# A change to a kernel

A Trainium2 kernel in raw Bass. Each change is traced through the code before it is run; then its result is given, and at the end why.

## The inputs

From the reference program:

~~~python
D_MODEL = 1024
BATCH = 1
SEQ = 512
DEPTH = 2
N_A_LAYERS = DEPTH // 2
N_B_LAYERS = DEPTH - N_A_LAYERS
LRU_WIDTH = D_MODEL * 3 // 2
LRU_BLOCKS = 16
LRU_BLOCK_W = LRU_WIDTH // LRU_BLOCKS
CONV_WIDTH = 4
LRU_C = 8.0
N_Q_HEADS = 16
N_KV_HEADS = 2
GROUP = N_Q_HEADS // N_KV_HEADS
HEAD_DIM = 64
ATT_WIDTH = N_Q_HEADS * HEAD_DIM
WINDOW = 128
BLOCK = 128
EPS = 1e-6
DEPTH_2 = 1
H_NSA = 4
H_DIL = 6
H_SB = 6
DIL_PAIRS = ((128, 1), (512, 4), (2048, 16))
N_DIL_GROUPS = len(DIL_PAIRS)
H_PER_DIL = H_DIL // N_DIL_GROUPS
CMP_LEN = 32
CMP_STRIDE = 16
CMP_HIDDEN = 128
SEL_BLOCK = 64
SEL_TOPK = 16
WIN_NSA = 512
Q_BLOCK = 128
D_FF = 4 * D_MODEL
N_SOFTMAX_HEADS = H_NSA + H_DIL
RMS_EPS = 1e-6
NEG_INF = -1e30
FORCE_BONUS = 1e4
NSA_Q_W = H_NSA * HEAD_DIM
NSA_KV_W = 6 * HEAD_DIM
NSA_GATE_W = 3 * H_NSA
DIL_W = 3 * H_DIL * HEAD_DIM
SB_W = 3 * H_SB * HEAD_DIM
D_PROJ = NSA_Q_W + NSA_KV_W + NSA_GATE_W + DIL_W + SB_W
D_CAT = (H_NSA + H_PER_DIL + H_SB) * HEAD_DIM
def setup_inputs(seed=0):
    out = dict(first_inputs(seed))
    for name, value in second_inputs(seed + 1).items():
        if name != "x":
            out[name + "_2"] = value
    return out
def setup_inputs(seed=0):
    import zlib
    import numpy as np
    out = dict(_drawn_inputs(seed))
    spreads = {}
    factors = {'a_norm_g': 4.885,
     'a_gate_r_b': 8.0,
     'a_gate_i_b': 8.0,
     'kv_norm_g': 8.0,
     'k_norm_g': 8.0,
     'b_norm_g': 8.0,
     'q_norm_g': 8.0,
     'sinks': 27.627,
     'norm_mix_2': 18.774,
     'norm_mlp_2': 27.88,
     'qk_gain_nsa_2': 40.587,
     'qk_gain_dil_2': 53.004,
     'cmp_pe_2': 24.816}
    for name, (base, spread) in spreads.items():
        noise = np.random.default_rng([zlib.crc32(name.encode()), seed]).standard_normal(out[name].shape)
        drawn = base * np.exp(spread * noise) if base else spread * noise
        out[name] = jnp.asarray(drawn.astype(out[name].dtype))
    for name, factor in factors.items():
        out[name] = (out[name] * factor).astype(out[name].dtype)
    return out
~~~

## The kernel

This version passes the check below. Parts that the changes do not touch are left out, as marked.

~~~python
from contextlib import ExitStack
import numpy as np
import concourse.bass as bass
from concourse import mybir
F32 = mybir.dt.float32
F32R = mybir.dt.float32r
ALU = mybir.AluOpType
ACT = mybir.ActivationFunctionType
AX = mybir.AxisListType
P = 128
D = 1024
S = 512
KD = D // P
TB = S // P
R = 1536
RT = R // P
NG = 4
HD = 64
EPS = 1e-6
BIG = 1e30
UNIT = 1024
RING = 4
GATE_TILES = [(0, 0), (1, 0), (0, 1), (1, 1), (2, 1), (1, 2), (2, 2)]
# ... lines 24 to 29 left out
U_GB = U_Q1 + 4
U_BOUT = U_GB + 6
# ... lines 32 to 42 left out
U_MLP = U_OUT2 + 8
MLP_CHUNKS = 4
UNITS = U_MLP + 16 * MLP_CHUNKS
NRG = 9
PC = {}
# ... lines 48 to 52 left out
NPAR = _at
A_P = 0
A_QRAW, A_SQH = 0, 2048
A_QT, A_KT, A_VS, A_SG = 4096, 8192, 9216, 9728
A_OT, A_BIAS, A_TAB = 13824, 14848, 16128
# ... lines 58 to 64 stand in the diff
A_ST, A_TMPO = A_BIAS + 512, A_BIAS + 1024
# ... lines 66 to 77 stand in the diff
def plan():
    seg1 = [("wout", m, "X") for m in range(8)] + [("kv", t, "A") for t in range(4)] + [("ssq", 1, "N")]
    seg1 += [("gate", 0, "D"), ("gate", 1, "D"), ("rstd", 1, "B")] + [("q0", t, "A") for t in range(4)]
# ... lines 81 to 87 left out
    bank, free, before = {}, {}, {}
# ... lines 89 to 106 left out
def attention_one():
    batches = [dict(kind="swa", head=h, pair=h // 2, half=h % 2, last=h % 2 == 1,
                    turn=h // 2) for h in range(16)]
    groups = [dict(b=h, n=n, w=[128 if n == 0 else 256]) for h in range(16) for n in range(TB)]
    return batches, groups
def attention_two():
    def nsa(p):
        return [dict(kind=kind, head=2 * p + h, x=x, pair=p, half=h, last=(h == 1 and x == 0))
                for h in range(2) for x, kind in ((1, "sel"), (2, "win"), (0, "cmp"))]
    def stick(p):
        return [dict(kind="stick", head=2 * p + h, pair=3 + p, half=h, last=h == 1) for h in range(2)]
    dil = [dict(kind="dil", head=h, pair=2, half=h, last=h == 1) for h in range(2)]
    batches = nsa(0) + stick(0) + nsa(1) + stick(1) + stick(2) + dil
    groups = []
    turn = 0
    for b, batch in enumerate(batches):
        batch["turn"] = turn
        turn += batch["last"]
# ... lines 125 to 134 left out
        kind = batches[g["b"]]["kind"]
# ... lines 136 to 143 left out
def two_block_kernel(nc, x_d, weights_d, params_d, tables_d, swa_d, ident_d, out_d):
    BANK, FREE, BEFORE = plan()
    ctx = ExitStack()
    with ctx:
        def sb(name, shape, dt=F32):
            return ctx.enter_context(nc.sbuf_tensor(name, shape, dt))
        def sem(name):
            return ctx.enter_context(nc.semaphore(name))
# ... lines 152 to 155 left out
        yh = sb("yh", [P, RT, S], F32R)
        yl = sb("yl", [P, RT, S], F32R)
        xh = sb("xh", [P, KD, S], F32R)
        xl = sb("xl", [P, KD, S], F32R)
        arena = sb("arena", [P, A_END])
        par = sb("par", [P, NPAR])
        ident = sb("ident", [P, P])
        ones = sb("ones", [P, P])
        rstd = sb("rstd", [P, S])
# ... lines 165 to 175 left out
        kcT = sb("kcT", [P, 32])
        vc = sb("vc", [P, HD])
        skc = sb("skc", [P, 1])
        B = [ctx.enter_context(nc.psum_tensor(f"bank{i}", [P, 512], F32)) for i in range(8)]
        def ar(at, *shape):
            n = int(np.prod(shape))
            v = arena[:, at:at + n]
            if len(shape) == 2:
                v = v.rearrange("p (a b) -> p a b", a=shape[0])
            if len(shape) == 3:
                v = v.rearrange("p (a b c) -> p a b c", a=shape[0], b=shape[1])
            return v
# ... lines 188 to 194 left out
        loaded = [sem(f"raw_loaded{i}") for i in range(RING)]
        held = sem("unit_held")
# ... lines 197 to 205 stand in the diff
        diag_ready = sem("diag_ready")
        rstd_ready = sem("rstd_ready")
        xh_ready = sem("xh_ready")
# ... lines 209 to 214 stand in the diff
        var_ready, var_root, y_ready = sem("var_ready"), sem("var_root"), sem("y_ready")
        pe_misc = sem("pe_misc")
        evac_a, evac_d = sem("evac_act"), sem("evac_dve")
        heads_raw = sem("heads_raw")
        heads_summed = sem("heads_summed")
# ... lines 220 to 224 left out
        cmp_ready = sem("cmp_ready")
        up_read, up_sq, ff_ready = sem("up_read"), sem("up_squared"), sem("ff_ready")
        down_read = sem("down_read")
        stored = sem("stored")
        FREESEM = {"A": evac_a, "D": evac_d, "X": x_new, "N": ssq_read, "B": rstd_ready}
# ... lines 230 to 236 stand in the diff
        misc = [0]
# ... lines 238 to 265 left out
        done[("G3", 3)] = (units_done, U_G3 + 4)
# ... lines 267 to 284 stand in the diff
            with sp_.Fori(1, UNITS // RING) as lap:
                for j in range(RING):
# ... lines 287 to 294 left out
        def _(pool):
            pool.memset(hold[:], 0.0).then_inc(held, 1)
            pool.wait_ge(held, 1)
            def split(u, j, lap, first):
                pool.wait_ge(loaded[j], 16 * lap + 16)
                if not first:
                    pool.wait_ge(units_done, u - RING + 1)
                pool.tensor_tensor(hold[:], hold[:], hold[:], ALU.add).then_inc(held, 1)
# ... lines 303 to 315 stand in the diff
        kT2 = ar(A_KT, 2, S)
# ... lines 317 to 321 left out
        bias = ar(A_BIAS, 1280)
        tabs = ar(A_TAB, NTAB)
        LOOK = 3
        def make_attention(a):
            batches, groups = attention_one() if a == 1 else attention_two()
            items = ITEMS1 if a == 1 else ITEMS2
            width, slots = (256, 6) if a == 1 else (512, 4)
            with_chunks(groups, batches, 2 if a == 1 else 4)
            probs = ar(A_P, 4, width)
# ... lines 331 to 343 stand in the diff
            def probs_of(i):
                g = groups[i]
                if batches[g["b"]]["kind"] == "dil":
                    return ar(A_P + (2048, 2432, 3200, 0)[g["n"]], sum(g["w"]))
                return probs[:, i % 4, :]
            def scores_ap(g, k):
                b, n = batches[g["b"]], g["n"]
                h, w, kind = b["head"], g["w"][k], b["kind"]
# ... lines 352 to 379 left out
            def pe_part(pe, item):
                def scores(i):
# ... lines 382 to 385 left out
                    if g["n"] == 0 and kind == "cmp":
                        pe.wait_ge(evac_a, FREE[("kcT", 0)][1])
                    if g["n"] == 0 and kind == "dil":
                        pe.wait_ge(evac_d, FREE[("dT", 5)][1])
# ... lines 390 to 399 stand in the diff
                    pe.wait_ge(s["probs"], i + 1)
                    col0 = probs_of(i)
                    for c, blocks in g["chunks"]:
                        if c >= 2:
                            pe.wait_ge(s[("pt_even", "pt_odd")[c % 2]], c // 2)
                        for j, (_, col, _, K) in enumerate(blocks):
                            mm = pe.transpose(B[3 + c % 2][0:K, j * P:(j + 1) * P], col0[:, col:col + K], ident[:])
                        mm.then_inc(s["pt_ready"], 1)
                def values(i):
                    g = groups[i]
                    b = g["b"]
                    if g["n"] == 0 and b >= 2:
                        pe.wait_ge(s["fin"], b - 1)
                    if g["n"] == 0 and batches[b]["kind"] in ("stick", "dil"):
                        pe.wait_ge(evac_a, FREE[("G4" if batches[b]["kind"] == "stick" else "G3", 3)][1])
                    first, total = True, sum(len(bl) for _, bl in g["chunks"])
                    for c, blocks in g["chunks"]:
                        pe.wait_ge(s[("pt_even", "pt_odd")[c % 2]], c // 2 + 1)
                        for j, (s_, _, kb, K) in enumerate(blocks):
                            total -= 1
                            mm = pe.matmul(B[5 + b % 2][:, g["n"] * HD:(g["n"] + 1) * HD],
                                           pt[0:K, c % slots, j * P:(j + 1) * P], value_ap(g, s_, kb, K),
                                           start=first, stop=total == 0)
                            first = False
                    mm.then_inc(s["o_done"], 1)
                def pair_turn(p):
                    pe.wait_ge(s["fin"], groups[pairs[p]]["b"] + 1)
                    if before7[("pair", p)]:
                        pe.wait_ge(*before7[("pair", p)])
# ... lines 429 to 443 stand in the diff
                        item(items[i])
            def act_part(act, item):
                def soft1(i):
                    g = groups[i]
# ... lines 448 to 461 stand in the diff
                                           bias=negm[:, g["b"] % 4, n:n + 1],
                                           accum_out=rsum[:, g["b"] % 4, n, k:k + 1])
                        col += w
                    e.then_inc(s["probs"], 1)
                    if b["kind"] == "swa" and n == TB - 1:
                        if g["b"] >= 2:
                            act.wait_ge(s["fin"], g["b"] - 1)
                        act.activation(esink[:, g["b"] % 2, :], negm[:, g["b"] % 4, :], ACT.Exp, scale=1.0,
                                       bias=par[:, PC["sinks"] + b["head"]:PC["sinks"] + b["head"] + 1])\
                           .then_inc(s["esum"], 1)
                def soft2(i):
# ... lines 473 to 486 stand in the diff
                        soft2(i + LOOK - 1)
                    if 0 <= i < ng:
# ... lines 489 to 498 left out
            def pt_copy(eng, c, blocks, copy):
                eng.wait_ge(s["pt_ready"], c + 1)
# ... lines 501 to 503 left out
                copy(pt[0:K, c % slots, 0:n], B[3 + c % 2][0:K, 0:n]).then_inc(s[("pt_even", "pt_odd")[c % 2]], 1)
            def stick_count(i):
                return sum(1 for g in groups[:i] if batches[g["b"]]["kind"] == "stick")
            def dve_part(dve, link, item):
                def make_bias(b):
                    kind, h = b["kind"], b["head"]
                    if kind == "swa":
                        parts = [(A_SWA - A_TAB, 256, float(np.exp2(np.float32(-8.0 * (h + 1) / 16))))]
                    elif kind == "cmp":
                        parts = [(T_CMP, 128, slope10(6 + h))]
                    elif kind in ("sel", "win"):
                        parts = [(T_DC, 512, slope10(6 + h))]
                    else:
                        parts = [(T_D0, 256, slope10(h)), (T_D1, 512, slope10(2 + h)), (T_D2, 512, slope10(4 + h))]
                    at = 0
                    for t, w, slope in parts:
                        last = dve.tensor_scalar(bias[:, at:at + w], ar(A_TAB + t, w), -slope, None, ALU.mult)
                        at += w
                    link(last)
                def mask1(i):
                    g = groups[i]
                    b, n = batches[g["b"]], g["n"]
# ... lines 526 to 531 stand in the diff
                    col = at = 0
                    for k, w in enumerate(g["w"]):
# ... lines 534 to 547 stand in the diff
                            tw = 256 if (kind == "swa" or (kind == "dil" and k == 0)) else 512
                            bb = bias[:, at + tw - w:at + tw]
                            at += tw
                        final = k == len(g["w"]) - 1
                        out_m = negm[:, g["b"] % 4, n:n + 1] if final else mtmp[:, k:k + 1]
                        if k > 0:
                            init = mtmp[:, k - 1:k]
                        elif kind == "swa":
                            init = nsink[:, b["head"]:b["head"] + 1]
# ... lines 557 to 564 stand in the diff
                    if batches[g["b"]]["kind"] != "stick":
# ... lines 566 to 579 stand in the diff
                    kind, p = b["kind"], b["turn"]
                    if p >= 2 and not b["half"]:
                        dve.wait_ge(s["pairT"], p - 1)
                    o = B[5 + bi % 2][:, 0:TB * HD].rearrange("p (n d) -> p n d", n=TB)
                    dst = otok[:, p % 2, :, HD * b["half"]:HD * b["half"] + HD]
                    rs = rsum[:, bi % 4, :, 0]
                    if kind == "swa":
                        dve.wait_ge(s["esum"], bi + 1)
                        link(dve.tensor_tensor(den[:], rs, esink[:, bi % 2, :], ALU.add))
                    elif kind == "dil":
                        link(dve.tensor_reduce(den[:], rsum[:, bi % 4, :, :], AX.X, ALU.add))
                    elif kind != "stick":
                        link(dve.tensor_scalar(den[:], rs, 1e-30, None, ALU.max))
                    if kind != "stick":
                        link(dve.reciprocal(den[:], den[:]))
                    if kind in ("cmp", "sel", "win"):
                        link(dve.tensor_tensor(den[:], den[:], gates[:, :, 3 * b["head"] + b["x"]], ALU.mult))
                    dve.wait_ge(s["o_done"], TB * (bi + 1))
                    if kind == "stick":
                        dve.tensor_copy(dst, o).then_inc(s["fin"], 1)
                        return
                    scale = den[:].unsqueeze(2).to_broadcast([P, TB, HD])
                    if kind in ("win", "cmp"):
                        link(dve.tensor_tensor(tmpo[:], o, scale, ALU.mult))
                        dve.tensor_tensor(dst, dst, tmpo[:], ALU.add).then_inc(s["fin"], 1)
                    else:
                        dve.tensor_tensor(dst, o, scale, ALU.mult).then_inc(s["fin"], 1)
                    dve.wait_ge(s["fin"], bi + 1)
                def pair_out(p):
# ... lines 609 to 638 stand in the diff
        nsink = sb("nsink", [P, 16])
        ATT1, ATT2 = make_attention(1), make_attention(2)
        @block.tensor
        def _(pe):
# ... lines 643 to 648 left out
            def feature_major(u, j, out, ah, al, n=KD, ready=None):
                pe.wait_ge(split_done, u + 1)
                for k in range(n):
                    if ready:
                        pe.wait_ge(ready[0], ready[1] + ready[2] * k)
                    mm = three(out, tile(wh, j, k), tile(wl, j, k), ah[:, k, :], al[:, k, :], k == 0, k == n - 1)
                mm.then_inc(units_done, 1)
# ... lines 656 to 659 left out
            def token_major(u0, units, width, name, ah, al, ready=None):
                per = KD // units
                for u in range(u0, u0 + units):
                    pe.wait_ge(split_done, u + 1)
                    for kk in range(per):
# ... lines 665 to 668 left out
                        for t in range(TB):
# ... lines 670 to 672 left out
                            mm = three(B[BANK[(name, t)]][:, 0:width], ah[:, k, ts], al[:, k, ts],
                                       wh[:, u % RING, cols], wl[:, u % RING, cols], k == 0, k == KD - 1)
                    mm.then_inc(units_done, 1)
            def gate_tile(j):
                u = done[("gate", j)][1] - 1
                if j < 4:
                    free(("gate", j))
# ... lines 680 to 705 stand in the diff
                            pe.wait_ge(sig_done, 6 * g)
# ... lines 707 to 710 left out
                for r in range(2):
                    pe.wait_ge(split_done, 8 * g + 7 + r)
                    for n, (ki, o) in enumerate(GATE_TILES):
                        bank = (6 + 3 * r + o) % 8
                        first = n == 0 or GATE_TILES[n - 1][1] != o
                        if first:
                            if bank < 3:
                                pe.wait_ge(xb_evac, 3 * g + bank + 1)
                            elif bank == 3:
# ... lines 720 to 725 stand in the diff
            rg_group(0, False)
            with pe.Fori(1, NG) as g:
                rg_group(g, True)
            pe.wait_ge(sig_done, 6 * NG)
# ... lines 730 to 846 left out
            def item(key):
# ... lines 848 to 855 left out
                else:
                    for t in range(TB):
                        src = (r1 if j < 3 else r2)[:, t, (j % 3) * P:(j % 3 + 1) * P]
                        mm = pe.transpose(B[7][:, t * P:(t + 1) * P], src, ident[:])
# ... lines 860 to 865 stand in the diff
                u = U_OUT2 + m
                feature_major(u, u % RING, B[m][:], yh, yl, n=6)
            def mlp_chunk(c, first, later):
# ... lines 869 to 890 stand in the diff
            with pe.Fori(1, MLP_CHUNKS) as c:
                mlp_chunk(c, False, True)
        @block.scalar
        def _(act):
# ... lines 895 to 901 left out
            def high_and_square(q, k, ready):
                act.wait_ge(*ready)
                act.activation(xh[:, k, :], x[:, k, :], ACT.Copy, scale=gain(NORM_UNITS[q], k)).then_inc(xh_ready, 1)
                act.activation(ar(A_P, KD, S)[:, k, :], x[:, k, :], ACT.Square).then_inc(sq_ready, 1)
# ... lines 906 to 916 stand in the diff
            xc, gt, rr, ii, aa, th = rg
            def rg_group(g, later):
                if later:
                    act.wait_ge(y_ready, g)
# ... lines 921 to 1042 left out
        def _(dve):
# ... lines 1044 to 1046 left out
            def link(ins):
                steps[0] += 1
                ins.then_inc(dve_step, 1)
                dve.wait_ge(dve_step, base[0] + steps[0])
# ... lines 1051 to 1061 left out
            def low_part(k, dh, dl, name, high_count):
# ... lines 1063 to 1068 stand in the diff
                dve.wait_ge(ssq_read, q + 1)
                rsqrt(P, TB, rx[:]).then_inc(rx_ready, 1)
                dve.wait_ge(rx_ready, q + 1)
                diag = ar(A_BIAS, TB, P)
                for t in range(TB):
                    d_ = dve.tensor_scalar(diag[:, t, :], ident[:], rx[:, t:t + 1], None, ALU.mult)
                d_.then_inc(diag_ready, 1)
# ... lines 1076 to 1088 stand in the diff
            dve.tensor_scalar(nsink[:], par[:, PC["sinks"]:PC["sinks"] + 16], -1.0, None, ALU.mult)
# ... lines 1090 to 1156 left out
            dve.wait_ge(y_ready, NG)
            for m in range(KD):
                wait_done(dve, ("wout", m))
                dve.tensor_tensor(x[:, m, :], B[m][:], x[:, m, :], ALU.add).then_inc(x_new, 1)
# ... lines 1161 to 1166 stand in the diff
                link(dve.tensor_tensor(rx2[:], rx[:], rx[:], ALU.mult))
# ... lines 1168 to 1211 left out
            for m in range(KD):
                wait_done(dve, ("bout", m))
# ... lines 1214 to 1219 stand in the diff
            def sum_heads(name, at, count):
# ... lines 1221 to 1229 left out
            dve.tensor_tensor(ct, B[BANK[("F", 0)]][:], rstd[:], ALU.mult).then_inc(evac_d, 1)
# ... lines 1231 to 1256 left out
                dve.scalar_tensor_tensor(out=st, in0=B[BANK[("F", j)]][:], scalar=HD ** -0.5 if j < 4 else 1.0,
                                         in1=rstd[:], op0=ALU.mult, op1=ALU.mult).then_inc(evac_d, 1)
# ... lines 1259 to 1277 left out
                    dve.scalar_tensor_tensor(out=xl[:, j, :], in0=B[7][:], scalar=hsc[:, 2:3] if j < 3 else gain("dil", 1),
                                             in1=xh[:, j, :], op0=ALU.mult, op1=ALU.subtract).then_inc(evac_d, 1)
            dve.wait_ge(evac_a, FREE[("nT", 3)][1])
            ATT2[2](dve, link, item)
            for m in range(KD):
                wait_done(dve, ("out2", m))
# ... lines 1284 to 1289 stand in the diff
            def mlp_chunk(c, first):
                def relu(i):
# ... lines 1292 to 1298 stand in the diff
                    dve.tensor_tensor(yl[:, i, :], sq2[:, i % 2, :], yh[:, i, :], ALU.subtract).then_inc(ff_ready, 1)
# ... lines 1300 to 1308 left out
def _tables():
    FAR = 1e33
    i = np.arange(P)[:, None]
    def dist(cols, first, ok):
        d = (first + i - np.arange(cols)[None, :]).astype(np.float64)
        return np.where(ok(d), d, FAR)
    t = np.zeros((P, NTAB), np.float32)
    t[:, T_D0:T_D0 + 256] = dist(256, 128, lambda d: (d >= 0) & (d <= 128))
# ... lines 1317 to 1323 stand in the diff
            t[:, T_CMP + 32 * n + w] = np.where((d >= 0) & (w < 31), d, FAR)
# ... lines 1325 to 1359 left out
    sq, sk, sv = np.split(w[:, 652 + 1152:], 3, axis=1)
# ... lines 1361 to 1367 left out
    up = _feature_units(a["w_up_2"][0])
# ... lines 1369 to 1397 left out
~~~

## The check

Each version is built for the chip and then run in the instruction-level simulator with its race detector on. The run must end, and the outputs must be finite and agree with the reference within bounds. A version can fail by a data race, a semaphore race, a deadlock, NaN or inf, wrong values, a read of memory that it has not written, or a refusal by the build. The simulator fills memory that was never written with NaN and refuses most reads of bytes that still belong to an earlier tile.

## Change 1, to the kernel above

~~~diff
--- before.py
+++ after.py
@@ -58,7 +58,7 @@
 A_SWA = A_BIAS + 768
 A_HID, A_KCR, A_KCD = A_BIAS + 1024, A_BIAS + 1088, A_BIAS + 1152
 A_RG = A_OT
-A_END = A_TAB + 2432
+A_END = A_TAB + 2048
 A_PT1, A_PT2 = 1024, 5120
 A_R0, A_R1, A_R2, A_SQG, A_CT, A_RAW = 0, 2048, 3584, 5120, 6656, 7168
 A_LT = 7168
@@ -66,12 +66,13 @@
 A_HIDT = A_BIAS + 512
 A_QRAW1 = A_SG + 2048
 A_TANH = 2560
+A_YT = (3584, A_BIAS + 256)
 A_VD, A_VST, A_VN, A_QN, A_KN = 8192, 9728, 11264, 11776, 12800
-T_D0, T_D1, T_D2, T_DC, T_STK, T_CMP = 0, 256, 768, 1280, 1792, 2304
-NTAB = 2432
+T_D0, T_D1, T_D2, T_DC, T_STK, T_CMP = 0, 256, 768, 1280, 1792, 1920
+NTAB = 2048
 ITEMS1 = {-2: ("gate", 4), 12: ("gate", 5), 26: ("gate", 6), 42: ("gate", 7)}
 ITEMS2 = {-2: ("G4", 0), 2: ("kcT", 0), 5: ("G4", 1), 10: ("G4", 2), 15: ("G4", 3), 22: ("F", 2), 25: ("F", 5),
-          30: ("G3", 0), 35: ("G3", 1), 40: ("G3", 2), 45: ("G3", 3), 50: ("F", 3), 54: ("F", 6),
+          30: ("G3", 0), 36: ("G3", 1), 40: ("G3", 2), 45: ("G3", 3), 50: ("F", 3), 54: ("F", 6),
           60: ("dT", 0), 61: ("dT", 1), 62: ("dT", 2), 63: ("dT", 3), 64: ("dT", 4), 65: ("dT", 5)}
 EVAC = {"gate": "D", "G4": "A", "kcT": "A", "F": "D", "G3": "A", "dT": "D"}
 F_UNIT = {0: U_F0, 1: U_FA, 4: U_FA + 1, 2: U_FB, 5: U_FB + 1, 3: U_FC, 6: U_FC + 1}
@@ -197,9 +198,11 @@
         high_done = sem("high_done")
         split_done = sem("split_done")
         units_done = sem("units_done")
-        in_x, in_par, in_tab = sem("in_x"), sem("in_par"), sem("in_tab")
+        in_x = [sem(f"in_x{i}") for i in range(4)]
+        in_par, in_ident, in_tab = sem("in_par"), sem("in_ident"), sem("in_tab")
         ones_set = sem("ones_set")
         sq_ready = sem("sq_ready")
+        sq_added = sem("sq_added")
         ssq_read = sem("ssq_read")
         root_ask, root_done = sem("root_ask"), sem("root_done")
         rx_ready = sem("rx_ready")
@@ -209,6 +212,7 @@
         xl_ready = sem("xl_ready")
         x_new = sem("x_new")
         dve_step = sem("dve_step")
+        pair_high = sem("pair_high")
         rg_high = sem("rg_high")
         xb_evac, gate_evac, xc_ready = sem("xb_evac"), sem("gate_evac"), sem("xc_ready")
         sig_done, decay_done = sem("sig_done"), sem("decay_done")
@@ -230,7 +234,7 @@
         att = {}
         for a in (1, 2):
             att[a] = {n: sem(f"{n}{a}") for n in (
-                "scores", "strip_read", "masked", "soft1", "soft2", "probs", "pt_ready", "pt_even", "pt_odd",
+                "scores", "read0_", "read1_", "read2_", "soft1", "probs", "pt_ready", "pt_even", "pt_odd",
                 "o_done", "fin", "pairT", "pair_done", "esum")}
         block = ctx.enter_context(nc.Block())
         done = {}
@@ -267,18 +271,23 @@
         done[("G4", 3)] = (units_done, U_G4 + 4)
         def wait_done(eng, key):
             eng.wait_ge(*done[key])
+        def up_bank(i, first):
+            return B[(0, 1, 2, 3, 6, 7, 0, 1)[i] if first else i % 4][:]
         NORM_UNITS = {0: "g_a", 1: "g_b", 2: "g_mix", 3: "g_mlp"}
         @block.sync
         def _(sp_):
-            sp_.dma_start(x[:], x_d).then_inc(in_x, 16)
             def load(j, ahead, u):
                 if ahead is not None:
                     sp_.wait_ge(split_done, ahead)
                 sp_.dma_start(raw[:, j, :], weights_d[u].rearrange("a p n -> (a p) n")).then_inc(loaded[j], 16)
+            sp_.dma_start(par[:], params_d).then_inc(in_par, 16)
             load(0, None, bass.ds(0, 1))
-            sp_.dma_start(par[:], params_d).then_inc(in_par, 16)
-            sp_.dma_start(ident[:], ident_d).then_inc(in_par, 16)
-            for j in range(1, RING):
+            for i in range(4):
+                sp_.dma_start(x[:, 2 * i:2 * i + 2, :], x_d[:, 2 * i:2 * i + 2, :]).then_inc(in_x[i], 16)
+                if i == 1:
+                    load(1, None, bass.ds(1, 1))
+            sp_.dma_start(ident[:], ident_d).then_inc(in_ident, 16)
+            for j in range(2, RING):
                 load(j, None, bass.ds(j, 1))
             sp_.dma_start(ar(A_TAB, NTAB), tables_d).then_inc(in_tab, 16)
             sp_.dma_start(ar(A_SWA, 256), swa_d).then_inc(in_tab, 16)
@@ -303,13 +312,35 @@
                 pool.tensor_scalar(wh[:, j, :], raw[:, j, :], 1.0, 1.0, ALU.mult, ALU.mult).then_inc(high_done, 1)
                 pool.wait_ge(high_done, u + 1)
                 pool.tensor_tensor(wl[:, j, :], raw[:, j, :], wh[:, j, :], ALU.subtract).then_inc(split_done, 1)
-            for j in range(RING):
-                split(j, j, 0, True)
-            with pool.Fori(1, UNITS // RING) as lap:
-                for j in range(RING):
-                    split(RING * lap + j, j, lap, False)
-            for u in range(UNITS // RING * RING, UNITS):
-                split(u, u % RING, u // RING, False)
+            def split_units(first, end):
+                u = first
+                while u < end and (u % RING or u < RING):
+                    split(u, u % RING, u // RING, u < RING)
+                    u += 1
+                if (end - u) // RING > 0:
+                    with pool.Fori(u // RING, end // RING) as lap:
+                        for j in range(RING):
+                            split(RING * lap + j, j, lap, False)
+                for u in range(max(u, end // RING * RING), end):
+                    split(u, u % RING, u // RING, False)
+            def split_pair(p):
+                yt = ar(A_YT[p % 2], 512)
+                pool.wait_ge(att[1]["pair_done"], p + 1)
+                pool.tensor_scalar(yh[:, p, :], yt, 1.0, 1.0, ALU.mult, ALU.mult).then_inc(pair_high, 1)
+                pool.wait_ge(pair_high, p + 1)
+                pool.tensor_tensor(yl[:, p, :], yt, yh[:, p, :], ALU.subtract).then_inc(y_ready, 1)
+            assert U_GB + 6 == U_BOUT and len(ITEMS1) == 4
+            done_pairs = 0
+            last = 0
+            for n, step in enumerate(sorted(ITEMS1)):
+                while 8 * done_pairs + 7 + 4 < step:
+                    split_pair(done_pairs)
+                    done_pairs += 1
+                split_units(last, U_BOUT + n + 1)
+                last = U_BOUT + n + 1
+            for p in range(done_pairs, 8):
+                split_pair(p)
+            split_units(last, UNITS)
         def head_rows(h):
             return slice(HD * (h % 2), HD * (h % 2) + HD)
         qT = ar(A_QT, 8, S)
@@ -331,13 +362,17 @@
             pt = ar(A_PT1, 6, 256) if a == 1 else ar(A_PT2, 4, 512)
             lterm = ar(A_LT, 2, 512)
             th = ar(A_TANH, 2, 512)
+            V_LAG = 2 if a == 1 else 1
+            FIN_LAG, TURN_LAG, OUT_LAG = V_LAG + 1, 4, 5
+            def strip_read(st):
+                return s[f"read{st % 3}_"], st // 3 + 1
             s = att[a]
             ng = len(groups)
             pairs = [i for i, g in enumerate(groups) if g["n"] == TB - 1 and batches[g["b"]]["last"]]
             before7, last7 = {}, None
-            for i in range(-LOOK - 1, ng + 3):
-                if i - 3 in pairs:
-                    p = pairs.index(i - 3)
+            for i in range(-LOOK - 1, ng + OUT_LAG):
+                if i - TURN_LAG in pairs:
+                    p = pairs.index(i - TURN_LAG)
                     before7[("pair", p)], last7 = last7, (s["pair_done"], p + 1)
                 if i in items:
                     before7[items[i]], last7 = last7, (FREESEM[EVAC[items[i][0]]], FREE[items[i]][1])
@@ -390,10 +425,12 @@
                     for k, w in enumerate(g["w"]):
                         st = g["strip0"] + k
                         if st >= 3:
-                            pe.wait_ge(s["strip_read"], st - 2)
+                            pe.wait_ge(*strip_read(st - 3))
                         terms = scores_ap(g, k)
                         for t, (q, kk) in enumerate(terms):
                             mm = pe.matmul(B[st % 3][:, 0:w], q, kk, start=t == 0, stop=t == len(terms) - 1)
+                            if kind == "stick" and t == 0:
+                                pe.matmul(B[st % 3][:, w - P:w], ident[:], ar(A_TAB + T_STK, P), start=False, stop=False)
                         mm.then_inc(s["scores"], 1)
                 def turn(i):
                     g = groups[i]
@@ -429,15 +466,15 @@
                     for t in range(TB):
                         mm = pe.transpose(B[7][:, t * P:(t + 1) * P], otok[:, p % 2, t, :], ident[:])
                     mm.then_inc(s["pairT"], 1)
-                for i in range(-LOOK - 1, ng + 3):
+                for i in range(-LOOK - 1, ng + OUT_LAG):
                     if 0 <= i + LOOK + 1 < ng:
                         scores(i + LOOK + 1)
                     if 0 <= i < ng:
                         turn(i)
-                    if 0 <= i - 1 < ng:
-                        values(i - 1)
-                    if i - 3 in pairs:
-                        pair_turn(pairs.index(i - 3))
+                    if 0 <= i - V_LAG < ng:
+                        values(i - V_LAG)
+                    if i - TURN_LAG in pairs:
+                        pair_turn(pairs.index(i - TURN_LAG))
                     if i in items:
                         if before7[items[i]]:
                             pe.wait_ge(*before7[items[i]])
@@ -448,14 +485,19 @@
                     b, n = batches[g["b"]], g["n"]
                     pr = probs_of(i)
                     if b["kind"] == "stick":
-                        act.wait_ge(s["masked"], stick_count(i) + 1)
-                        w = g["w"][0]
-                        lt = lterm[:, i % 2, 0:w]
-                        act.activation(lt, lt, ACT.Exp).then_inc(s["soft1"], 1)
-                        act.wait_ge(s["soft1"], stick_count(i) * 2 + 1)
+                        st, w = g["strip0"], g["w"][0]
+                        lt, n3 = lterm[:, i % 2, 0:w], 3 * stick_count(i)
+                        act.wait_ge(s["scores"], st + 1)
+                        if n3 >= 6:
+                            act.wait_ge(*strip_read(st - 2))
+                        act.activation(lt, B[st % 3][:, 0:w], ACT.Abs).then_inc(s["soft1"], 1)
+                        act.wait_ge(s["soft1"], n3 + 1)
+                        act.activation(lt, lt, ACT.Exp, scale=-1.0).then_inc(s["soft1"], 1)
+                        act.wait_ge(s["soft1"], n3 + 2)
                         act.activation(lt, lt, ACT.Ln, bias=1.0).then_inc(s["soft1"], 1)
                         return
-                    act.wait_ge(s["strip_read"], g["strip0"] + len(g["w"]))
+                    for st in range(g["strip0"], g["strip0"] + len(g["w"])):
+                        act.wait_ge(*strip_read(st))
                     col = 0
                     for k, w in enumerate(g["w"]):
                         e = act.activation(pr[:, col:col + w], pr[:, col:col + w], ACT.Exp, scale=-1.0,
@@ -473,14 +515,14 @@
                     g = groups[i]
                     if batches[g["b"]]["kind"] != "stick":
                         return
-                    act.wait_ge(s["soft2"], stick_count(i) + 1)
+                    act.wait_ge(*strip_read(g["strip0"]))
                     pr = probs_of(i)[:, 0:g["w"][0]]
                     act.activation(pr, pr, ACT.Exp).then_inc(s["probs"], 1)
                 def copy_out(i):
                     for c, blocks in groups[i]["chunks"]:
-                        if c % 2 == 1:
+                        if c % 2 == 1 or a == 1:
                             pt_copy(act, c, blocks, lambda o, i_: act.activation(o, i_, ACT.Copy))
-                for i in range(-LOOK, ng + 3):
+                for i in range(-LOOK, ng + OUT_LAG):
                     if 0 <= i + LOOK < ng:
                         soft1(i + LOOK)
                     if 0 <= i + LOOK - 1 < ng:
@@ -526,6 +568,8 @@
                     kind = b["kind"]
                     if n == 0 and kind not in ("stick", "win"):
                         make_bias(b)
+                    if kind == "stick":
+                        return
                     if i >= 4:
                         dve.wait_ge(s["pt_ready"], groups[i - 4]["chunks"][-1][0] + 1)
                     pr = probs_of(i)
@@ -534,14 +578,6 @@
                         st = g["strip0"] + k
                         dve.wait_ge(s["scores"], st + 1)
                         z = B[st % 3][:, 0:w]
-                        if kind == "stick":
-                            dve.tensor_tensor(pr[:, 0:w], z, tabs[:, T_STK + 512 - w:T_STK + 512], ALU.add)\
-                               .then_inc(s["strip_read"], 1)
-                            dve.wait_ge(s["strip_read"], st + 1)
-                            dve.scalar_tensor_tensor(out=lterm[:, i % 2, 0:w], in0=pr[:, 0:w], scalar=-1.0,
-                                                     in1=pr[:, 0:w], op0=ALU.mult, op1=ALU.min)\
-                               .then_inc(s["masked"], 1)
-                            return
                         if kind == "cmp":
                             bb = bias[:, 32 * n:32 * n + 32]
                         else:
@@ -557,8 +593,8 @@
                         else:
                             init = 1e29 if kind == "cmp" else BIG
                         dve.tensor_tensor_reduce(pr[:, col:col + w], z, bb, -1.0, init, ALU.add, ALU.min, out_m)\
-                           .then_inc(s["strip_read"], 1)
-                        dve.wait_ge(s["strip_read"], st + 1)
+                           .then_inc(strip_read(st)[0], 1)
+                        dve.wait_ge(*strip_read(st))
                         col += w
                 def mask2(i):
                     g = groups[i]
@@ -566,14 +602,17 @@
                         return
                     w = g["w"][0]
                     lt, pr = lterm[:, i % 2, 0:w], probs_of(i)[:, 0:w]
-                    dve.wait_ge(s["soft1"], 2 * stick_count(i) + 2)
-                    link(dve.scalar_tensor_tensor(out=lt, in0=pr, scalar=0.0, in1=lt, op0=ALU.max, op1=ALU.add))
+                    z = B[g["strip0"] % 3][:, 0:w]
+                    dve.wait_ge(s["soft1"], 3 * stick_count(i) + 3)
+                    link(dve.scalar_tensor_tensor(out=lt, in0=z, scalar=0.0, in1=lt, op0=ALU.max, op1=ALU.add))
                     link(dve.tensor_tensor_scan(lt[:, ::-1], ones[:, 0:1].to_broadcast([P, w]), lt[:, ::-1],
                                                 0.0, ALU.mult, ALU.add))
-                    dve.tensor_tensor(pr, pr, lt, ALU.subtract).then_inc(s["soft2"], 1)
+                    if i >= 4:
+                        dve.wait_ge(s["pt_ready"], groups[i - 4]["chunks"][-1][0] + 1)
+                    dve.tensor_tensor(pr, z, lt, ALU.subtract).then_inc(strip_read(g["strip0"])[0], 1)
                 def copy_out(i):
                     for c, blocks in groups[i]["chunks"]:
-                        if c % 2 == 0:
+                        if c % 2 == 0 and a == 2:
                             pt_copy(dve, c, blocks, dve.tensor_copy)
                 def finish(bi):
                     b = batches[bi]
@@ -609,30 +648,29 @@
                     dve.wait_ge(s["pairT"], p + 1)
                     to = batches[groups[pairs[p]]["b"]]["pair"]
                     if a == 1:
-                        yt = ar(A_BIAS + 256, 512)
+                        yt = ar(A_YT[p % 2], 512)
                         dve.wait_ge(tanh_done, p + 1)
+                        if p >= 2:
+                            dve.wait_ge(y_ready, NG + p - 1)
                         link(dve.scalar_tensor_tensor(out=yt, in0=th[:, p % 2, :], scalar=1.0, in1=sg[:, p, :],
                                                       op0=ALU.add, op1=ALU.mult))
                         dve.tensor_tensor(yt, B[7][:], yt, ALU.mult).then_inc(s["pair_done"], 1)
-                        dve.wait_ge(s["pair_done"], p + 1)
-                        link(dve.tensor_copy(yh[:, to, :], yt))
-                        dve.tensor_tensor(yl[:, to, :], yt, yh[:, to, :], ALU.subtract).then_inc(y_ready, 1)
                     else:
                         link(dve.tensor_copy(yh[:, to, :], B[7][:]))
                         dve.tensor_tensor(yl[:, to, :], B[7][:], yh[:, to, :], ALU.subtract).then_inc(s["pair_done"], 1)
-                for i in range(-LOOK, ng + 3):
+                for i in range(-LOOK, ng + OUT_LAG):
                     if 0 <= i + LOOK < ng:
                         mask1(i + LOOK)
                     if 0 <= i + LOOK - 1 < ng:
                         mask2(i + LOOK - 1)
                     if 0 <= i < ng:
                         copy_out(i)
-                    if 0 <= i - 1 < ng and groups[i - 1]["n"] == TB - 1:
-                        finish(groups[i - 1]["b"])
+                    if 0 <= i - FIN_LAG < ng and groups[i - FIN_LAG]["n"] == TB - 1:
+                        finish(groups[i - FIN_LAG]["b"])
                     if i - 1 in items:
                         item(items[i - 1])
-                    if i - 3 in pairs:
-                        pair_out(pairs.index(i - 3))
+                    if i - OUT_LAG in pairs:
+                        pair_out(pairs.index(i - OUT_LAG))
             return pe_part, act_part, dve_part, len(pairs)
         def slope10(i):
             return float(np.exp2(np.float32(-8.0) * np.float32(i + 1) / np.float32(10)))
@@ -680,26 +718,24 @@
                 feature_major(u, u % RING, B[BANK[("gate", j)]][:], xh, xl,
                               ready=(xl_ready, KD + 2, 2) if j == 0 else None)
             def sum_squares(q, bank):
-                sq = ar(A_P, KD, S)
-                for k in range(KD):
-                    pe.wait_ge(sq_ready, KD * q + k + 1)
-                    for t in range(TB):
-                        mm = pe.matmul(bank[:, t:t + 1], sq[:, k, t * P:(t + 1) * P], ones[:, 0:1],
-                                       start=k == 0 and t == 0, stop=k == KD - 1, skip_group_check=True)
+                pe.wait_ge(sq_added, (KD - 1) * (q + 1))
+                for t in range(TB):
+                    mm = pe.matmul(bank[:, t:t + 1], ar(A_P, S)[:, t * P:(t + 1) * P], ones[:, 0:1],
+                                   start=t == 0, stop=t == TB - 1, skip_group_check=True)
                 mm.then_inc(pe_misc, 1)
             def spread_rstd(q, bank):
                 pe.wait_ge(diag_ready, q + 1)
                 pe.matmul(bank[:], ones[:], ar(A_BIAS, 512), start=True, stop=True).then_inc(pe_misc, 1)
             pe.wait_ge(ones_set, 1)
-            sum_squares(0, B[0])
-            spread_rstd(0, B[1])
             def rg_group(g, later):
                 for i in range(3):
                     if later:
                         pe.wait_ge(sig_done, 6 * g - 3 + i)
-                    elif i < 2:
-                        pe.wait_ge((ssq_read, rstd_ready)[i], 1)
                     feature_major(8 * g + i, i, B[i][:], xh, xl, ready=(xl_ready, 1, 1) if not later and i == 0 else None)
+                    if not later and i == 1:
+                        sum_squares(0, B[6])
+                    if not later and i == 2:
+                        spread_rstd(0, B[7])
                 for i in range(3):
                     if later:
                         if i == 0:
@@ -720,6 +756,8 @@
                                 pe.wait_ge(gate_evac, 3 * g + 1)
                             elif later:
                                 pe.wait_ge(sig_done, 6 * g - 11 + bank)
+                            else:
+                                pe.wait_ge((ssq_read, rstd_ready)[bank - 6], 1)
                         mm = three(B[bank][:], tile(wh, 2 + r, n), tile(wl, 2 + r, n), yh[:, 9 + ki, :], yl[:, 9 + ki, :],
                                    first, n == 6 or GATE_TILES[n + 1][1] != o)
                     mm.then_inc(units_done, 1)
@@ -860,6 +898,7 @@
                     mm.then_inc(pe_misc, 1)
             pe.wait_ge(evac_a, FREE[("nT", 3)][1])
             pe.wait_ge(evac_d, FREE[("F", 4)][1])
+            pe.wait_ge(in_tab, 32)
             ATT2[0](pe, item)
             pe.wait_ge(att[2]["pair_done"], ATT2[3])
             for m in range(KD):
@@ -869,22 +908,24 @@
                 for i in range(KD):
                     if later:
                         pe.wait_ge(up_read, KD * c + i - 3)
-                    elif i >= 4:
-                        pe.wait_ge(up_read, i - 3)
-                    else:
+                    elif i >= 6:
+                        pe.wait_ge(up_read, i - 5)
+                    elif i < 4:
                         pe.wait_ge(x_new, 2 * KD + i + 1)
-                    feature_major(U_MLP + 16 * c + i, (U_MLP + i) % RING, B[i % 4][:], xh, xl,
+                    feature_major(U_MLP + 16 * c + i, (U_MLP + i) % RING, up_bank(i, first), xh, xl,
                                   ready=(xl_ready, 4 * KD + 1, 1) if first and i == 0 else None)
                     if first and i == 1:
                         pe.wait_ge(x_new, 3 * KD)
                         sum_squares(3, B[4])
-                    if first and i == 2:
+                    if first and i == 3:
                         spread_rstd(3, B[5])
                 for m in range(KD):
                     if later or m >= 4:
                         pe.wait_ge(down_read, KD * c + m - 3)
                     elif m < 2:
                         pe.wait_ge((ssq_read, rstd_ready)[m], 4)
+                    else:
+                        pe.wait_ge(up_read, m + 3)
                     feature_major(U_MLP + 16 * c + 8 + m, (U_MLP + m) % RING, B[4 + m % 4][:], yh, yl,
                                   ready=(ff_ready, KD * c + 1, 1) if m == 0 else None)
             mlp_chunk(0, True, False)
@@ -906,11 +947,11 @@
             def take_rstd(q, bank):
                 wait_done(act, ("rstd", q))
                 act.activation(rstd[:], bank[:], ACT.Copy).then_inc(rstd_ready, 1)
-            act.wait_ge(in_par, 32)
+            act.wait_ge(in_par, 16)
             for k in range(KD):
-                high_and_square(0, k, (in_x, 16))
+                high_and_square(0, k, (in_x[k // 2], 16))
             root()
-            take_rstd(0, B[1])
+            take_rstd(0, B[7])
             act.wait_ge(lam_ask, 1)
             act.activation(sp[:, 1, :], sp[:, 1, :], ACT.Exp).then_inc(lam_done, 1)
             rg = [ar(1545 + 1536 * i, 3, 512) for i in range(6)]
@@ -1063,6 +1104,12 @@
                 dve.wait_ge(xh_ready, high_count)
                 dve.scalar_tensor_tensor(out=dl[:, k, :], in0=x[:, k, :], scalar=gain(name, k), in1=dh[:, k, :],
                                          op0=ALU.mult, op1=ALU.subtract).then_inc(xl_ready, 1)
+            def add_square(q, k):
+                if k > 0:
+                    sq = ar(A_P, KD, S)
+                    dve.wait_ge(sq_ready, KD * q + k + 1)
+                    dve.tensor_tensor(sq[:, 0, :], sq[:, 0, :], sq[:, k, :], ALU.add).then_inc(sq_added, 1)
+                    dve.wait_ge(sq_added, (KD - 1) * q + k)
             def token_norm(q, bank):
                 wait_done(dve, ("ssq", q))
                 dve.tensor_scalar(v4[:, 0, 0:TB], bank[:, 0:TB], 1.0 / D, EPS, ALU.mult, ALU.add).then_inc(ssq_read, 1)
@@ -1076,13 +1123,15 @@
             dve.memset(kcT[:], 0.0)
             dve.memset(ones[:], 1.0).then_inc(ones_set, 1)
             dve.wait_ge(ones_set, 1)
+            dve.wait_ge(in_par, 16)
             ub = ar(0, 3, 515)
             xc, gt, rr, ii, aa, th = [ar(1545 + 1536 * i, 3, 512) for i in range(6)]
-            dve.wait_ge(in_x, 16)
-            dve.wait_ge(in_par, 32)
             for k in range(KD):
+                dve.wait_ge(in_x[k // 2], 16)
                 low_part(k, xh, xl, "g_a", k + 1)
-            token_norm(0, B[0])
+                add_square(0, k)
+            dve.wait_ge(in_ident, 16)
+            token_norm(0, B[6])
             dve.tensor_scalar(hsc[:, 0:1], gain("q", 0), HD ** -0.5, None, ALU.mult)
             dve.tensor_scalar(hsc[:, 1:2], gain("nsa", 0), HD ** -0.5, None, ALU.mult)
             dve.tensor_scalar(hsc[:, 2:3], gain("dil", 0), HD ** -0.5, None, ALU.mult)
@@ -1161,6 +1210,7 @@
                 dve.wait_ge(x_new, m + 1)
                 low_part(m, yh, yl, "g_kv", KD + 2 * m + 1)
                 low_part(m, xh, xl, "g_b", KD + 2 * m + 2)
+                add_square(1, m)
             token_norm(1, B[BANK[("ssq", 1)]])
             def head_scales(n):
                 v = head_view(0, n)
@@ -1214,6 +1264,7 @@
                 dve.tensor_tensor(x[:, m, :], B[m][:], x[:, m, :], ALU.add).then_inc(x_new, 1)
                 dve.wait_ge(x_new, KD + m + 1)
                 low_part(m, xh, xl, "g_mix", 3 * KD + m + 1)
+                add_square(2, m)
             token_norm(2, B[BANK[("ssq", 2)]])
             r0, r1, r2 = ar(A_R0, TB, 384), ar(A_R1, TB, 384), ar(A_R2, TB, 384)
             sqg = ar(A_SQG, TB, 384)
@@ -1284,6 +1335,7 @@
                 dve.tensor_tensor(x[:, m, :], B[m][:], x[:, m, :], ALU.add).then_inc(x_new, 1)
                 dve.wait_ge(x_new, 2 * KD + m + 1)
                 low_part(m, xh, xl, "g_mlp", 4 * KD + m + 1)
+                add_square(3, m)
             token_norm(3, B[4])
             up, sq2 = ar(A_P + 4096, 2, 512), ar(A_P + 5120, 2, 512)
             dve.wait_ge(rstd_ready, 4)
@@ -1292,7 +1344,7 @@
                     dve.wait_ge(units_done, U_MLP + 16 * c + i + 1)
                     if not first or i >= 2:
                         dve.wait_ge(up_sq, KD * c + i - 1)
-                    dve.scalar_tensor_tensor(out=up[:, i % 2, :], in0=B[i % 4][:], scalar=0.0, in1=rstd[:],
+                    dve.scalar_tensor_tensor(out=up[:, i % 2, :], in0=up_bank(i, first), scalar=0.0, in1=rstd[:],
                                              op0=ALU.max, op1=ALU.mult).then_inc(up_read, 1)
                 def low(i):
                     dve.wait_ge(up_sq, KD * c + i + 1)
@@ -1317,7 +1369,7 @@
     t[:, T_D1:T_D1 + 512] = dist(512, 384, lambda d: (d >= 0) & (d % 4 == 0))
     t[:, T_D2:T_D2 + 512] = dist(512, 384, lambda d: (d >= 0) & (d % 16 == 0))
     t[:, T_DC:T_DC + 512] = dist(512, 384, lambda d: d >= 0)
-    t[:, T_STK:T_STK + 512] = np.where(dist(512, 384, lambda d: d > 0) < FAR, 0.0, -BIG)
+    t[:, T_STK:T_STK + P] = np.where(dist(P, 0, lambda d: d > 0) < FAR, 0.0, -BIG)
     for n in range(TB):
         for w in range(32):
             d = n * P + np.arange(P) - (16 * w + 31)
~~~

### Trace

1. Hunks in order.
 - Constants: A_END and NTAB lose 384 columns; T_STK shrinks to 128 columns; T_CMP moves to 1920; A_YT gives two yt buffers; one G3 item moves from 35 to 36.
 - Semaphores: in_x[4], in_ident, sq_added, pair_high; `strip_read` becomes read0_, read1_, read2_; `masked` and `soft2` go.
 - Sync: the x load is split in four and reordered. Pool: split_units and split_pair now write yh/yl for attention 1.
 - Attention: lags of 2 to 5; the stick mask is added by a matmul; ACT reads stick scores from PSUM; mask1 returns early for stick; mask2 reads B[strip0 % 3] and frees it.
 - Sum of squares: DVE adds, then four matmuls. Norm 0 uses banks 6 and 7. The MLP uses up_bank.

2. Table space. T_STK 1792 + 128 = 1920, and T_CMP 1920 + 128 = 2048 = NTAB. The old stick slice `T_STK + 512 - w` ended in the diagonal block, d = i - c > 0, with zeros before it; `dist(P, 0, ...)` is that block. `B[st % 3][:, w - P:w]` places it at the right end. Equal in value.

3. yt buffers. In attention 1, probs fill 0..1024, pt 1024..2560, th 2560..3584, and A_YT[0] fills 3584..4096, below A_QT at 4096. A_YT[1] is 15104..15616, after the 256 bias columns (14848..15104) and before A_SWA at 15616. They fit.

4. Loads. ACT waits in_par 16 and in_x[k // 2] for each k; DVE waits the same, then in_ident before token_norm multiplies ident. PE first meets ident data through diag_ready. Every printed reader has its wait.

5. Does Pool lock against PE or DVE? Steps are -2, 12, 26, 42. At -2 units 0..U_BOUT are split; unit U_BOUT needs gate 4, done by PE at step -2. Then 11 < 12, so pair 0 precedes unit U_BOUT+1, whose gate 5 runs at step 12. PE transposes pair 0 at 7 + 4 = 11 and DVE finishes it at 12, the same pair_done that gate 5 waits for. Before step 26 comes pair 1; before 42 come pairs 2 and 3. DVE's pair_out(2), at 28, needs y_ready NG + 1, pair 0, already split. pair_out(4), at 44, needs pair 2. No cycle there. Pool's writes of yh follow pair_done, which follows pairT on PE and so the earlier PE reads of yh.

6. split_units at the edges: units 0..3 singly, then Fori(1, end // 4), then the tail. A call of one unit takes either the while loop or the final range, never both. The final call aligns, loops to UNITS // RING and finishes. Each unit is covered once.

7. Norm 0: sum_squares in B[6], spread in B[7]. The gate tiles first use bank 6, then 7, behind `pe.wait_ge((ssq_read, rstd_ready)[bank - 6], 1)`. sq_added counts 7 per norm, matching (KD - 1) * (q + 1). This holds.

8. MLP first chunk: banks 0,1,2,3,6,7,0,1. Unit i = 6 waits up_read 1, i = 7 waits 2. Down m = 2 in bank 6 waits up_read 5 (i = 4), and m = 3 in bank 7 waits 6. At c = 1, i = 0, bank 0 was last used by i = 6, though the wait is only 5; the down units of chunk 0 already waited for ff_ready of all eight k, which follow those reads. Closed.

9. Stick arithmetic: z = -1e30 gives Abs 1e30, Exp(-1e30) = 0, Ln(1) = 0, max(z, 0) = 0; z minus the scan stays hugely negative and its Exp is 0. Finite. `mm.then_inc(s["scores"], 1)` rides on the last term, so the mask matmul is covered only if stick has at least two terms; scores_ap is left out, and nothing is rested on it.

10. Who frees a strip now? For non-stick, mask1's tensor_tensor_reduce increments strip_read(st). For stick, mask1 returns and only mask2's last subtract increments it. DVE's loop runs `mask1(i + LOOK)` first and `mask2(i + LOOK - 1)` after. So when DVE enters mask1 of group g, the bank of group g-1, if stick, is still held. Previously mask1 itself freed it.

11. Stick followed by a one-strip group: strip S held by group g-1, group g uses S+1, and PE needs strip_read(S-2), from mask1 or mask2 of an earlier group. Free. A group of three strips would need S+1, S+2 and S+3, and S+3 needs `pe.wait_ge(*strip_read(st - 3))`, that is S itself. Is there such a group right after stick?

12. Batches: nsa(0) 6, stick(0) 2, nsa(1) 6, stick(1) 2, stick(2) 2, dil 2, with four groups each: 80. finish waits `o_done` TB * (bi + 1) and fires at n = TB - 1, so groups go in batch order with n rising. Group 71 is the last stick, group 72 is dil n = 0. make_bias for dil lays down three parts (256, 512, 512), stepped by `at += tw` per k, so a dil group has three widths. The probs offsets agree: 2432 - 2048 = 384 = 3 x 128 for n = 0, and 3200 - 2432 = 768 = 3 x 256.

13. Run it. Group 71 holds strip S. PE step 68 calls scores(72): S+1 waits strip_read(S-2), S+2 waits strip_read(S-1), from groups 69 and 70, satisfied by mask2 at DVE steps 67 and 68. S+3 waits strip_read(S). DVE step 69 calls mask1(72): k = 0 and k = 1 pass, then k = 2 waits `scores` at S+4, the completion of strip S+3. The increment of strip_read(S) is in mask2(71), which stands after mask1(72) at that same DVE step. PE waits on DVE and DVE on PE.

14. Can another engine break it? ACT does soft1(71) and then has nothing that increments the read semaphores. Pool and Sync have none either. VectorE runs a strict FIFO, per the Trainium skill's PSUM page, so mask2 cannot pass the blocked wait.

15. Ranking: the cycle of step 13 follows from program order alone and occurs on every schedule, near the end of attention 2. The mask signal of step 9 depends on an unseen line. The forecast is a hang at the first dilated group.

Verdict before the run: it deadlocks (chance of passing: 6 in 100).

### Result

The version deadlocked.

~~~text
DeadlockException: Deadlock detected!
simulate(): machine quiescent with 13 timeline(s) still parked — deadlock:
  Core 0: DVE waits for PE, PE waits for DVE.
  The program has branches, so an instruction said to be still to come may never run.
  Core 0: DVE is stuck at I-8810 (EventSemaphore, just before kernel.py:546): pt_ready2 (Sem175) is 68 and must be >= 69. PE I-4307 (Matmult, kernel.py:443) would add 1, but comes 4 instructions after I-4302, where PE is stuck; 19 more instructions would add to it.
  Core 0: PE is stuck at I-4302 (Matmult, kernel.py:431): read2_2 (Sem172) is 23 and must be >= 24. DVE I-9391 (ISA, kernel.py:595) would add 1, but comes 15 instructions after I-8810, where DVE is stuck; 8 more instructions would add to it.
  Core 0: ACT is stuck at I-6784 (EventSemaphore, just before kernel.py:503): read0_2 (Sem170) is 24 and must be >= 25. DVE I-9389 (ISA, kernel.py:595) would add 1, but comes 9 instructions after I-8810, where DVE is stuck; 7 more instructions would add to it.
  Core 0: PL is s
~~~

## Trying a fix

Step 13 found the cycle: PE, in scores(72), needs strip 71 freed (read2_2 23, not 24) for strip 74. DVE stops earlier than told: copy_out(68) needs pt_ready2 69 from turn(68), behind scores(72). Swapping mask1 and mask2 at step 69 is insufficient; mask2(71) must precede copy_out(68).

~~~diff
--- before.py
+++ after.py
@@ -662,6 +662,8 @@
                     if 0 <= i + LOOK < ng:
                         mask1(i + LOOK)
-                    if 0 <= i + LOOK - 1 < ng:
-                        mask2(i + LOOK - 1)
+                    for j in (i + LOOK - 1, i + LOOK):
+                        wide = 0 <= j < ng - 1 and len(groups[j + 1]["w"]) > 2
+                        if 0 <= j < ng and wide == (j == i + LOOK):
+                            mask2(j)
                     if 0 <= i < ng:
                         copy_out(i)
~~~

At DVE step 68, mask2(70) and then mask2(71) now run before copy_out(68). ACT reaches soft1(71) without turn(68), and pt_ready2 68 already covers group 67, so strip 71 is freed and scores(72) can finish. The read2_ counts also come in strip order. Every mask2 still runs once. The risk is a hidden fault in the rest of the dilated groups or in the MLP banks and sums, which this run never reached. Chance of passing: 80 in 100.

The patched version passed the check.

The pass bears out the cycle and the patch cures it; the patched version was not run on a chip. It gives up one overlap: the one-step lag between `soft1(71)` and `mask2(71)`. The try's "mask2(71) must precede copy_out(68)" holds only if PE's order is kept. Another place is PE's loop, with `turn(68)` before `scores(72)`, together with `mask2` before `mask1` in DVE's loop; that was not run.

## Why change 1 failed

The rule is that a strip's release has to come, in DVE's program order, before every wait that depends on the PE instruction blocked on that strip. It comes from the code's order of instructions. Before the change `mask1` itself incremented `strip_read` for a stick group, ahead of that step's `copy_out`. The Trainium skill's PSUM page says that VectorE's queue is strict FIFO and that MATMULs start in program order, so a chip would hang too (not run).

The trace in hindsight. The forecast was right. Steps 10 to 13 decided it, and step 13 is partly false: it says "DVE step 69 calls mask1(72): k = 0 and k = 1 pass, then k = 2 waits", but DVE never gets there, as the try says. The `mask1(72)` block is a second cycle behind the first, and the patched version removes both by running `mask2(71)` in step 68. The PE side of step 13 is exact.

Step 12 inferred the three widths from `make_bias` and `probs_of`, as the lines building the groups are left out; the message bears it out. The lines that number the strips and the chunks are left out too. That strip 71 belongs to group 71 and chunk 68 to group 68 is inferred, and the message's counts for `read2_2` and `pt_ready2` agree with it. Step 9's doubt about a single-term stick rested on the left-out `scores_ap`. The patched version keeps that matmul and passed, so a stick group likely has at least two terms.

Step 1 has two slips that do not bear on the fault: `V_LAG` is 1 in attention 2, so the lags run from 1 to 5, and only `split_pair` writes yh and yl, while `split_units` splits the weights.

To carry over. When a change moves the release of a rotating bank to a later stage of a software pipeline, list for each group the earlier releases that its producer waits for. Check that each of them precedes, in the consumer's program order, every wait that depends on the blocked producer. Begin with the group that takes the most banks, since it reaches back to the latest release.
